# A change to a kernel

A Trainium2 kernel in Tile. Each change is traced through the code before it is run; then its result is given, and at the end why.

## The inputs

From the reference program:

~~~python
D_MODEL = 1024
BATCH = 1
SEQ = 1024
DEPTH = 1
DEC_BATCH = 8
DEC_SEQ = 4
PAST_LEN = 1024
PAGE_SIZE = 128
D_CONV = D_MODEL
CONV_WIDTH = 3
HEAD_DIM = 64
HEADS_PER_GROUP = 8
DILATED_GROUPS = ((128, 1), (512, 4), (2048, 16))
N_GROUPS = 3
D_ATT = HEADS_PER_GROUP * HEAD_DIM
D_QKV = N_GROUPS * D_ATT
D_FF = 4 * D_MODEL
N_BUCKETS = 32
MAX_DISTANCE = 2048
BLOCK = 128
N_MOD = 6
RMS_EPS = 1e-6
ATT_SCALE = HEAD_DIM ** -0.5
PROJ_SIZES = (D_CONV, D_CONV, D_CONV, D_QKV, D_QKV, D_QKV, D_MODEL, D_MODEL)
D_PROJ = 3 * D_CONV + 3 * D_QKV + 2 * D_MODEL
kernel_name = "gated_conv_dilated_swa_hybrid_step"
_drawn_inputs = setup_inputs
def setup_inputs(seed: int = 0) -> dict:
    key = jax.random.key(seed)
    ks = jax.random.split(key, 32)
    f32 = jnp.float32
    def nrm(k, shape, scale=1.0):
        return jax.random.normal(k, shape, f32) * scale
    wb = [min(w, PAST_LEN) for (w, _) in DILATED_GROUPS]
    kv = lambda kk, n: nrm(kk, (DEPTH, DEC_BATCH, n, HEADS_PER_GROUP, HEAD_DIM))
    return {
        "x_prompt": nrm(ks[0], (BATCH, SEQ, D_MODEL)),
        "x_sample": nrm(ks[1], (DEC_BATCH, DEC_SEQ, D_MODEL)),
        "c_prompt": nrm(ks[2], (BATCH, D_MODEL)),
        "c_sample": nrm(ks[3], (DEC_BATCH, D_MODEL)),
        "state_conv": nrm(ks[4], (DEPTH, DEC_BATCH, CONV_WIDTH - 1, D_CONV)),
        "cache_k1": kv(ks[5], wb[0]),
        "cache_v1": kv(ks[6], wb[0]),
        "cache_k2": kv(ks[7], wb[1]),
        "cache_v2": kv(ks[8], wb[1]),
        "cache_k3": kv(ks[9], wb[2]),
        "cache_v3": kv(ks[10], wb[2]),
        "rel_bias": nrm(ks[11], (N_BUCKETS, N_GROUPS * HEADS_PER_GROUP), 0.5),
        "norm1_g": 1.0 + nrm(ks[12], (DEPTH, D_MODEL), 0.02),
        "norm2_g": 1.0 + nrm(ks[13], (DEPTH, D_MODEL), 0.02),
        "w_ada": nrm(ks[14], (DEPTH, D_MODEL, N_MOD * D_MODEL), 0.5 * D_MODEL ** -0.5),
        "b_ada": nrm(ks[15], (DEPTH, N_MOD * D_MODEL), 0.02),
        "w_in": nrm(ks[16], (DEPTH, D_MODEL, D_PROJ), D_MODEL ** -0.5),
        "conv_w": nrm(ks[17], (DEPTH, CONV_WIDTH, D_CONV), CONV_WIDTH ** -0.5),
        "q_norm_g": 1.0 + nrm(ks[18], (DEPTH, HEAD_DIM), 0.02),
        "k_norm_g": 1.0 + nrm(ks[19], (DEPTH, HEAD_DIM), 0.02),
        "w_conv_out": nrm(ks[20], (DEPTH, D_CONV, D_MODEL), D_CONV ** -0.5),
        "w_attn_out": nrm(ks[21], (DEPTH, D_ATT, D_MODEL), D_ATT ** -0.5),
        "w_o": nrm(ks[22], (DEPTH, D_MODEL, D_MODEL), D_MODEL ** -0.5),
        "w_mlp_in": nrm(ks[23], (DEPTH, D_MODEL, D_FF), D_MODEL ** -0.5),
        "w_mlp_out": nrm(ks[24], (DEPTH, D_FF, D_MODEL), D_FF ** -0.5),
    }
def setup_inputs(seed=0):
    import zlib
    import numpy as np
    out = dict(_drawn_inputs(seed))
    spreads = {}
    factors = {'rel_bias': 5.202, 'norm2_g': 6.183, 'q_norm_g': 26.903, 'k_norm_g': 7.802}
    for name, (base, spread) in spreads.items():
        noise = np.random.default_rng([zlib.crc32(name.encode()), seed]).standard_normal(out[name].shape)
        drawn = base * np.exp(spread * noise) if base else spread * noise
        out[name] = __import__('jax').numpy.asarray(drawn.astype(out[name].dtype))
    for name, factor in factors.items():
        out[name] = (out[name] * factor).astype(out[name].dtype)
    return out
~~~

## The kernel

This version passes the check below. Parts that the changes do not touch are left out, as marked.

~~~python
from collections import deque
from contextlib import ExitStack
import numpy as np
import concourse.bass as bass
import concourse.tile as tile
from concourse import mybir
F32 = mybir.dt.float32
F32R = mybir.dt.float32r
AF = mybir.ActivationFunctionType
ALU = mybir.AluOpType
AX = mybir.AxisListType
PSUM = bass.MemoryType.PSUM
DRAM = bass.MemoryType.DRAM
P = 128
T = 1056
NP = 1024
CH = 352
NCH = 3
KD = 8
NPC2 = NP - 2 * CH
NB = 8
NT = 4
HD = 64
EPS = 1e-6
NEG = -1.0e30
LOW = -3.0e38
RW = 383
DIL = (1, 4, 16)
NBLK = 8
class Trunk:
    def __init__(self, ctx, tc, t):
        self.tc, self.nc, self.t = tc, tc.nc, t
        pool = lambda **kw: ctx.enter_context(tc.tile_pool(**kw))
        self.cp = pool(name="const", bufs=1)
        self.pg = pool(name="pages", bufs=36)
        self.ck = pool(name="chunks", bufs=8)
        self.wp = pool(name="weights", bufs=3)
        self.sm = pool(name="small", bufs=3)
        self.pp = pool(name="psum", bufs=1, space=PSUM)
        self.dp = pool(name="scratch", bufs=1, space=DRAM)
        self.bg = deque()
        self.paced = deque()
        self.pause = 0
        self.credit = 0.0
        self.rate = 0.0
        self.items = deque()
        self.bias = None
        self.done = False
        self.work = 0.0
        self.later = []
        self.act_load = 0.0
        self.dve_load = 0.0
    def page(self, name, shape=(P, T), dt=F32):
        return self.pg.tile(list(shape), dt, name=name, tag="pg")
    def chunk(self, name, shape=(P, CH), dt=F32):
        return self.ck.tile(list(shape), dt, name=name, tag="ck")
    def bank(self, tag):
        tag = {"ada": "s"}.get(tag, tag)
        bufs = {"g": 3, "s": 2}.get(tag, 1)
        return self.pp.tile([P, 512], F32, name="ps_" + tag, tag="ps_" + tag, bufs=bufs)
    def evac(self, out, in_):
        n = 1
        for d in in_.shape[1:]:
            n *= d
        a, d = 0.2 + n / 1120.0, 0.12 + n / 960.0
        if self.act_load + a <= self.dve_load + d:
            self.act_load += a
            self.nc.scalar.copy(out, in_)
        else:
            self.dve_load += d
            self.nc.vector.tensor_copy(out, in_)
    def slot(self):
        due = [f for n, f in self.later if n <= 1]
        self.later = [(n - 1, f) for n, f in self.later if n > 1]
        for f in due:
            f()
        self.credit = min(self.credit + self.rate, 2 * self.rate) if self.bg else 0.0
        before = self.credit
        while self.bg and self.credit > 0:
            try:
                cost = next(self.bg[0])
                if cost is None:
                    break
                self.credit -= cost
            except StopIteration:
                self.bg.popleft()
        self.work = max(0.0, self.work - (before - self.credit))
        self.pause -= 1
        while self.paced and self.pause <= 0:
            try:
                self.pause += next(self.paced[0])
            except StopIteration:
                self.paced.popleft()
    def flush_later(self):
        while self.later:
            due = [f for n, f in self.later if n <= 1]
            self.later = [(n - 1, f) for n, f in self.later if n > 1]
            for f in due:
                f()
    def flush_bg(self):
        while self.bg:
            for _ in self.bg.popleft():
                pass
    def split(self, hi, lo, src, n, hi_on="act", lo_on="dve"):
        nc = self.nc
        if hi_on == "act":
            nc.scalar.copy(hi, src)
        else:
            nc.vector.tensor_copy(hi, src)
        eng = nc.vector if lo_on == "dve" else nc.gpsimd
        eng.tensor_tensor(out=lo, in0=src, in1=hi.bitcast(F32), op=ALU.subtract)
    def plan_weights(self, srcs):
        self.srcs = srcs
        self.raw, self.wt = {}, {}
        self.nload = self.nprep = 0
    def load_to(self, i):
        while self.nload <= min(i, len(self.srcs) - 1):
            w = self.wp.tile([P, 1024], F32, name="wraw", tag="wraw", bufs=2)
            self.nc.sync.dma_start(out=w, in_=self.srcs[self.nload])
            self.raw[self.nload] = w
            self.nload += 1
    def prep_to(self, i):
        while self.nprep <= min(i, len(self.srcs) - 1):
            self.load_to(self.nprep)
            w = self.raw.pop(self.nprep)
            hi = self.wp.tile([P, 1024], F32R, name="whi", tag="whi", bufs=3)
            lo = self.wp.tile([P, 1024], F32R, name="wlo", tag="wlo", bufs=3)
            for s in (slice(0, 512), slice(512, 1024)):
                self.split(hi[:, s], lo[:, s], w[:, s], 512)
            self.wt[self.nprep] = (hi, lo)
            self.nprep += 1
            self.load_to(self.nprep + 1)
    def gemm(self, ps, w, blocks, ops):
        hi, lo = w
        seq = []
        for b, (xh, xl) in zip(blocks, ops):
            s = slice(b * P, (b + 1) * P)
            seq += [(hi[:, s], xh), (hi[:, s], xl), (lo[:, s], xh)]
        n = len(seq)
        for i, (a, x) in enumerate(seq):
            if i == n // 2 and n > 12:
                self.slot()
            self.nc.tensor.matmul(ps, a, x, start=(i == 0), stop=(i == n - 1))
    def sumsq_mm(self, ss, ones, sqh, sql, start, stop):
        self.nc.tensor.matmul(ss, ones, sqh, start=start, stop=False)
        self.nc.tensor.matmul(ss, ones, sql, start=False, stop=stop)
    def neg_rstd(self, out, ss, tmp, r0, eps_ap, eps):
        self.rstd_a(ss, tmp, r0, eps_ap)
        self.rstd_b(out, ss, tmp, r0, eps)
    def rstd_a(self, ss, tmp, r0, eps_ap):
        nc = self.nc
        nc.scalar.activation(tmp, ss, AF.Ln, bias=eps_ap)
        nc.scalar.activation(r0, tmp, AF.Exp, scale=-0.5)
        nc.scalar.activation(tmp, r0, AF.Square, scale=float(0.5 ** 0.5))
    def rstd_b(self, out, ss, tmp, r0, eps):
        nc = self.nc
        nc.vector.scalar_tensor_tensor(out=tmp, in0=ss, scalar=eps, in1=tmp, op0=ALU.add, op1=ALU.mult)
        nc.vector.scalar_tensor_tensor(out=out, in0=tmp, scalar=1.5, in1=r0, op0=ALU.subtract, op1=ALU.mult)
    def modulate(self, k, c, src, r, mul_t, add_t, hi, lo):
        nc = self.nc
        y = self.chunk("y_mod")
        if r is not None:
            nc.vector.tensor_tensor(out=y, in0=src, in1=r, op=ALU.mult)
            src = y
        n = NPC2 if c == 2 else CH
        if k % 2:
            nc.scalar.activation(y[:, :n], src[:, :n], AF.Identity, bias=add_t[:, k, 0:1], scale=mul_t[:, k, 0:1])
        else:
            nc.vector.tensor_scalar(y[:, :n], src[:, :n], mul_t[:, k, 0:1], add_t[:, k, 0:1], op0=ALU.mult, op1=ALU.add)
        if c == 2:
            v, w = (a[:, n:CH].rearrange("p (b t) -> p b t", t=NT) for a in (y, src))
            for a, tt, op in ((w, mul_t, ALU.mult), (v, add_t, ALU.add)):
                nc.vector.tensor_tensor(
                    out=v, in0=a, in1=tt[:, k, 1:9].unsqueeze(2).to_broadcast([P, NB, NT]), op=op)
        self.split(hi, lo, y, CH, lo_on="pool" if k % 2 else "dve")
    def start(self):
        nc, t = self.nc, self.t
        c = self.cp
        self.cT = c.tile([P, KD, 32], F32, name="cT")
        nc.sync.dma_start(out=self.cT, in_=t["cT"])
        xp = [self.page("x") for _ in range(KD)]
        def load_x(ch):
            s = slice(ch * CH, (ch + 1) * CH)
            for k in range(KD):
                nc.sync.dma_start(out=xp[k][:, s], in_=t["xT"][:, k, s])
        load_x(0)
        self.load_to(0)
        self.ident = c.tile([P, P], F32, name="ident")
        nc.scalar.dma_start(out=self.ident, in_=t["ident"])
        blk = c.tile([P, P], F32, name="blk")
        nc.scalar.dma_start(out=blk, in_=t["blk"])
        vec = c.tile([P, 128], F32, name="vec")
        nc.scalar.dma_start(out=vec, in_=t["vec"])
        load_x(1)
        wada = self.ada_loads(0, range(KD))
        load_x(2)
        self.load_to(1)
        self.b_ada, self.g1, self.g2 = vec[:, 0:48], vec[:, 48:56], vec[:, 56:64]
        self.cw = vec[:, 64:88].rearrange("p (a k) -> p a k", a=3)
        eps = c.tile([P, 2], F32, name="eps")
        nc.vector.memset(eps[:, 0:1], 1024 * EPS)
        nc.vector.memset(eps[:, 1:2], 64 * EPS)
        self.eps = eps
        self.ones_r = c.tile([P, P], F32R, name="ones_r")
# ... lines 205 to 207 left out
        sig = self.chunk("sig", (P, KD * 32))
        cflat = self.cT.rearrange("p a b -> p (a b)")
        nc.scalar.activation(sig, cflat, AF.Sigmoid)
        nc.vector.tensor_tensor(out=cflat, in0=cflat, in1=sig, op=ALU.mult)
        nc.scalar.preload_act_table_set("natural_log_exp_and_others")
        self.blk_r = c.tile([P, P], F32R, name="blk_r")
        nc.vector.tensor_copy(self.blk_r, blk)
        self.qkg = c.tile([P, 2], F32, name="qkg")
        nc.vector.tensor_scalar(self.qkg[:, 0:1], vec[:, 88:89], -1.0, None, op0=ALU.mult)
        nc.vector.tensor_scalar(self.qkg[:, 1:2], vec[:, 89:90], -8.0, None, op0=ALU.mult)
        self.modT = c.tile([P, 48, 9], F32, name="modT")
        self.mul1 = c.tile([P, KD, 9], F32, name="mul1")
        def stats(ch):
            s = slice(ch * CH, (ch + 1) * CH)
            ss = self.bank("ada")[:, :CH]
            for k in range(KD):
                sq = self.chunk("sq")
                nc.scalar.activation(sq, xp[k][:, s], AF.Square)
                nc.tensor.matmul(ss, one, sq, start=(k == 0), stop=(k == KD - 1))
                if k % 2:
                    yield 300
            tmp, r0, r = self.chunk("ln"), self.chunk("r0"), self.chunk("r")
            self.neg_rstd(r, ss, tmp, r0, eps[:, 0:1], 1024 * EPS)
            yield 300
            for k in range(KD):
                nc.vector.tensor_tensor(out=xp[k][:, s], in0=xp[k][:, s], in1=r, op=ALU.mult)
                if k % 2:
                    yield 300
        def apply(ch):
            s = slice(ch * CH, (ch + 1) * CH)
            for k in range(KD):
                self.modulate(k, ch, xp[k][:, s], None, self.mul1, self.add1, self.xh[k][:, s], self.xl[k][:, s])
                if k % 2:
                    yield 300
        def rest():
            self.load_to(2)
            yield from apply(1)
            yield from stats(2)
            yield from apply(2)
        for ch in range(2):
            for _ in stats(ch):
                pass
        self.prep_to(0)
# ... lines 251 to 255 left out
        self.xl = [self.page("xl", dt=F32R) for _ in range(KD)]
        for _ in apply(0):
            pass
        self.bg.append(rest())
    def mod_mul(self, out, t0, g):
        nc = self.nc
        nc.vector.tensor_scalar(out, self.modT[:, t0:t0 + 8, :], -32.0, -32.0, op0=ALU.mult, op1=ALU.add)
        nc.vector.tensor_tensor(out=out, in0=out, in1=g.unsqueeze(2).to_broadcast([P, KD, 9]), op=ALU.mult)
    def ada_loads(self, r, ks):
        ws = {}
        for k in ks:
            for h in range(2):
                w = self.page("wada", (P, 1024))
                self.nc.sync.dma_start(
                    out=w, in_=self.t["w_ada"][k * P:(k + 1) * P, r * 2048 + h * 1024:r * 2048 + (h + 1) * 1024])
                ws[k, h] = w
        return ws
    def ada(self, r, ws=None):
        nc = self.nc
        acc = self.bank("ada")
        for k in range(KD):
            if r and k % 4 == 0:
                ws = self.ada_loads(r, range(k, k + 4))
                yield 8
            for c in range(4):
                nc.tensor.matmul(
                    acc[32 * c:32 * c + 32, :], self.cT[:, k, :], ws[k, c // 2][:, (c % 2) * 512:(c % 2 + 1) * 512],
                    start=(k == 0), stop=(k == KD - 1), tile_position=(0, 32 * c))
            if k % 4 == 3:
                yield 1
        m = self.page("ada_m", (P, 512))
        nc.vector.tensor_copy(m, acc)
        tr = self.bank("pt")
        yield 1
        for b in range(4):
            nc.tensor.transpose(tr[:, b * P:(b + 1) * P], m[:, b * P:(b + 1) * P], self.ident)
        v = tr.rearrange("p (b c x) -> p c b x", b=4, x=32)
        for c in range(4):
            j = r * 16 + c * 4
            nc.vector.tensor_tensor(
                out=self.modT[:, j:j + 4, :], in0=v[:, c, :, 0:9],
                in1=self.b_ada[:, j:j + 4].unsqueeze(2).to_broadcast([P, 4, 9]), op=ALU.add)
        yield 1
    def bias_rows(self):
        nc, t = self.nc, self.t
        rel = self.sm.tile([32, 24], F32, name="rel", tag="rel", bufs=1)
        nc.sync.dma_start(out=rel, in_=t["rel_bias"])
        self.z = [self.dp.tile([8, P * RW], F32, name=f"z{g}") for g in range(3)]
        rows = self.dp.tile([3, 8, 384], F32, name="rows")
        mk = self.page("mk", (8, 384))
        nc.sync.dma_start(out=mk, in_=t["row_mask"])
        for g in range(3):
            oh = self.page("oh", (32, 384))
            nc.sync.dma_start(out=oh, in_=t["row_onehot"][g])
            ps = self.bank("o")
            nc.tensor.matmul(ps[0:8, 0:384], rel[:, 8 * g:8 * g + 8], oh, start=True, stop=True)
            rw = self.page("rw", (8, 384))
            nc.vector.tensor_tensor(out=rw, in0=ps[0:8, 0:384], in1=mk, op=ALU.add)
            nc.sync.dma_start(out=rows[g], in_=rw)
            yield 1000
        for g in range(3):
            src = rows[g]
            nc.sync.dma_start(
                out=self.z[g].rearrange("h (i y) -> h i y", y=RW),
                in_=src[:, 0:RW].unsqueeze(1).to_broadcast([8, P, RW]))
            yield 1000
    def load_bias(self, g, j):
        nc = self.nc
        z = self.z[g]
        W = 256 if g < 2 else 128
        b = self.page("bias", (P, 2, 256))
        if g < 2:
            for hh in range(2):
                o = (2 * j + hh) * P * RW + 127
                nc.sync.dma_start(out=b[:, hh, :], in_=bass.AP(tensor=z.tensor, offset=z.offset + o, ap=[[RW - 1, P], [1, 256]]))
        else:
            nc.gpsimd.memset(b[:, :, 0:W], NEG)
            for hh in range(2):
                for q in range(2):
                    o = (2 * j + hh) * P * RW + 255
                    nc.sync.dma_start(out=b[64 * q:64 * q + 64, hh, 64 * q:64 * q + 64],
                                      in_=bass.AP(tensor=z.tensor, offset=z.offset + o, ap=[[RW - 1, 64], [1, 64]]))
        return b
    def perm(self, page, g, c):
        n0 = c * CH
        n = NPC2 if c == 2 else CH
        if g == 0:
            return page[:, n0:n0 + n], None
        d = DIL[g]
        L = NP // d
        a0 = n0 // d
        return page[:, 0:NP].rearrange("p (r a) -> p r a", r=d)[:, :, a0:a0 + n // d], d
    def put(self, page, g, c, fn):
        n = NPC2 if c == 2 else CH
        dst, d = self.perm(page, g, c)
        if d is None:
            fn(dst, slice(0, n), None)
        else:
            fn(dst, slice(0, n), d)
        if c == 2:
            fn(page[:, NP:T], slice(n, CH), None)
    def qk_epilogue(self, is_k, g, j, c, ps, st):
# ... lines 358 to 365 left out
        self.split(sqh, sql, sq, CH, hi_on="dve")
        def stats():
            ss = self.bank("ss")[:, :CH]
            self.sumsq_mm(ss, self.blk_r, sqh, sql, True, True)
            r0 = self.chunk("r0")
            self.rstd_a(ss, sq, r0, self.eps[:, 1:2])
            self.later.append((1, lambda: scale(ss, r0)))
        def scale(ss, r0):
            self.rstd_b(r0, ss, sq, r0, 64 * EPS)
            nc.vector.scalar_tensor_tensor(
                out=qc, in0=qc, scalar=self.qkg[:, is_k:is_k + 1], in1=r0, op0=ALU.mult, op1=ALU.mult)
            if c == 2:
                self.later.append((1, finish))
# ... lines 379 to 393 left out
        def f():
            o = self.t["v_out"][g]
            if g == 1:
                self.nc.sync.dma_start(
                    out=o[j, :, 0:512].rearrange("p (r a) -> p r a", r=4),
                    in_=page[:, 0:NP].rearrange("p (r a) -> p r a", r=4)[:, :, P:2 * P])
                self.nc.sync.dma_start(out=o[j, :, 512:544], in_=page[:, NP:T])
            elif g == 0:
                self.nc.sync.dma_start(out=o[j], in_=page[:, NP - P:T])
            else:
                self.nc.sync.dma_start(out=o[j], in_=page)
        self.later.append((3, f))
    def v_epilogue(self, g, j, c, ps, st):
        if c == 0:
            st["v"] = self.page("v")
        def cp(dst, s, d):
            a = ps[:, s]
            if d is not None:
                a = a.rearrange("p (a r) -> p r a", r=d)
            self.evac(dst, a)
        self.put(st["v"], g, c, cp)
        if c == 2:
            self.store_v(g, j, st["v"])
    def conv_h(self, m, c, ps, st):
        if c == 0:
            st["h"] = self.page("h")
        self.evac(st["h"][:, c * CH:(c + 1) * CH], ps[:, :CH])
    def conv_c(self, m, c, ps, st):
        nc = self.nc
        n = NPC2 if c == 2 else CH
        if c == 0:
            st["u"] = self.page("u", (P, NP + 2))
            st["us"] = self.sm.tile([P, NB, 6], F32, name="us", tag="us", bufs=2)
# ... lines 427 to 446 left out
    def conv_b(self, m, c, ps, st):
        s = slice(c * CH, (c + 1) * CH)
        y = st["y"]
        self.nc.vector.tensor_tensor(out=y[:, s], in0=ps[:, :CH], in1=y[:, s], op=ALU.mult)
        if c == 2:
            self.later.append((2, lambda: self.nc.sync.dma_start(out=self.yb_d[m], in_=y)))
    def gate(self, i, c, ps, st):
        if c == 0:
            st["g"] = self.page("graw")
        gp = st["g"]
        self.evac(gp[:, c * CH:(c + 1) * CH], ps[:, :CH])
        if c == 2:
            self.later.append((3, lambda: self.nc.sync.dma_start(out=self.gate_d[i], in_=gp)))
    def attn_tiles(self, g):
        if g < 2:
            d = DIL[g]
            L = NP // d
# ... lines 464 to 473 left out
    def add_unit(self, g, j, q, k, v):
        u = dict(g=g, j=j, q=q, k=k, v=v, bias=self.bias, vt=None)
        tiles = self.attn_tiles(g)
        for i, tl in enumerate(tiles):
            self.items.append((u, tl, i == 0, i == len(tiles) - 1))
            self.work += 650 + 650 * tl[2]
        self.work += 1000
    def values(self, u):
        nc, v = self.nc, u["v"]
        u["vt"] = vt = self.page("vt", (P, 8, P))
        for h, tag in enumerate(("pt", "o")):
            b = self.bank(tag)
            for i in range(4):
                nc.tensor.transpose(b[:, i * P:(i + 1) * P], v[:, (4 * h + i) * P:(4 * h + i + 1) * P], self.ident)
            self.evac(vt[:, 4 * h:4 * h + 4, :], b.rearrange("p (i f) -> p i f", i=4))
            yield 450
    def sample_values(self, u):
        g, j = u["g"], u["j"]
        b = self.bank("o")
        self.nc.tensor.transpose(b[0:32, 0:P], u["v"][:, NP:T], self.ident)
        self.evac(self.vnew[32 * g:32 * g + 32, j * P:(j + 1) * P], b[0:32, 0:P])
    def attention(self):
        st = {}
        s1 = s2 = None
        while True:
            it = self.items.popleft() if self.items and not self.paced else None
            if it is None and s1 is None and s2 is None:
                if self.done:
                    return
                yield None
                continue
            if it is not None:
                if it[2]:
                    if it[0]["bias"] is None:
                        it[0]["bias"] = self.load_bias(it[0]["g"], it[0]["j"])
                    yield from self.values(it[0])
                self.att_scores(it, st)
                yield 650.0
            else:
                yield None
            if s1 is not None:
                self.att_tr(s1, st)
                yield 220.0 * s1[1][2]
            else:
                yield None
            if s2 is not None:
                self.att_pv(s2, st)
                yield 430.0 * s2[1][2]
                if s2[3]:
                    self.sample_values(s2[0])
                    yield 100.0
            s1, s2 = it, s1
    def att_scores(self, it, st):
        nc = self.nc
        u, tl = it[0], it[1]
        q, k, bias = u["q"], u["k"], u["bias"]
        q0, k0, nk, b0, _, _ = tl
        N = nk * P
        ps = [self.bank("s") for _ in range(2)]
        S = self.page("S", (P, 1024))
        ot = self.sm.tile([P, 2, 66], F32, name="ot", tag="ot", bufs=3)
        ng = self.sm.tile([P, 2], F32, name="ng", tag="ng", bufs=3)
        for x, (a, b) in enumerate((("hi", "hi"), ("hi", "lo"), ("lo", "hi"))):
            for hh in range(2):
                pr = slice(64 * hh, 64 * hh + 64)
                nc.tensor.matmul(ps[hh][:, :N], q[a][pr, q0:q0 + P], k[b][pr, k0:k0 + N], start=(x == 0), stop=(x == 2))
        for hh in range(2):
            nc.vector.tensor_tensor_reduce(
                out=S[:, hh * 256:hh * 256 + N], in0=ps[hh][:, :N], in1=bias[:, hh, b0:b0 + N],
                scale=1.0, scalar=LOW, op0=ALU.add, op1=ALU.max, accum_out=ot[:, hh, 64:65])
        nc.vector.tensor_scalar(ng, ot[:, :, 64], -1.0, None, op0=ALU.mult)
        for hh in range(2):
            s = S[:, hh * 256:hh * 256 + N]
            nc.scalar.activation(s, s, AF.Exp, bias=ng[:, hh:hh + 1], accum_out=ot[:, hh, 65:66])
        st[id(it)] = (S, ot)
    def att_tr(self, it, st):
        nk = it[1][2]
        S, ot = st[id(it)]
        ps = self.bank("pt")
        for hh in range(2):
            for kt in range(nk):
                c = hh * nk + kt
                self.nc.tensor.transpose(
                    ps[:, c * P:(c + 1) * P], S[:, hh * 256 + kt * P:hh * 256 + (kt + 1) * P], self.ident)
        self.evac(S[:, 512:512 + 2 * nk * P], ps[:, 0:2 * nk * P])
    def att_pv(self, it, st):
        nc = self.nc
        u, tl = it[0], it[1]
        g, j, vt = u["g"], u["j"], u["vt"]
        q0, k0, nk, _, r, qt = tl
        S, ot = st.pop(id(it))
        ps = self.bank("o")
        for hh in range(2):
            for kt in range(nk):
                c = hh * nk + kt
                nc.tensor.matmul(
                    ps[:, hh * HD:(hh + 1) * HD], S[:, 512 + c * P:512 + (c + 1) * P],
                    vt[:, k0 // P + kt, hh * HD:(hh + 1) * HD], start=(kt == 0), stop=(kt == nk - 1))
        self.evac(ot[:, :, 0:HD], ps[:, 0:P].rearrange("p (h d) -> p h d", h=2))
        o = self.o_d[g]
        cols = slice(2 * j * 66, (2 * j + 2) * 66)
        if g == 0:
            dst = o[q0:q0 + P, cols]
        elif g == 1:
            dst = o.rearrange("(a r) f -> r a f", r=4)[r, qt * P:(qt + 1) * P, cols]
        else:
            dst = o.rearrange("(a r) f -> r a f", r=16)[2 * r:2 * r + 2, :, cols]
        of = ot.rearrange("p h f -> p (h f)")
        if g == 2:
            for x in range(2):
                nc.sync.dma_start(out=dst[x], in_=of[64 * x:64 * x + 64])
        else:
            nc.sync.dma_start(out=dst, in_=of)
    def decode(self):
# ... lines 588 to 590 left out
        rel4 = self.sm.tile([P, 24], F32, name="rel4", tag="rel4", bufs=1)
# ... lines 592 to 598 left out
        bn = self.sm.tile([P, 2, 96], F32, name="bn", tag="bn", bufs=1)
# ... lines 600 to 611 left out
        W = 10
        loaded = []
        def take(n, ahead):
            while len(loaded) < min(n + ahead, len(plan)):
                shape, src = plan[len(loaded)]
                w = self.page("kv", shape)
                nc.sync.dma_start(out=w, in_=src)
                loaded.append(w)
# ... lines 620 to 639 left out
        ps = self.bank("pt")
# ... lines 641 to 643 left out
        ps = self.bank("pt")
# ... lines 645 to 653 left out
        for Q in range(2):
# ... lines 655 to 657 left out
            S = self.page("Sd", (P, 992))
# ... lines 659 to 679 left out
            mx = self.sm.tile([P, 8], F32, name="mx", tag="mx", bufs=2)
# ... lines 681 to 733 left out
    def merge(self):
        nc = self.nc
        self.oh = [self.page("oh", dt=F32R) for _ in range(4)]
        self.ol = [self.page("ol", dt=F32R) for _ in range(4)]
        def load(p):
            og = []
            for g in range(3):
                w = self.page("og", (P, 2, 528))
                nc.sync.dma_start(out=w, in_=self.o_d[g].rearrange("(i p) f -> p i f", p=P)[:, 2 * p:2 * p + 2, :])
                og.append(w)
            return og
        for j in range(4):
            self.split(self.oh[j][:, NP:T], self.ol[j][:, NP:T], self.os[:, j, :], 32)
        nxt = load(0)
        yield 4000
        for p in range(4):
            og = [w.rearrange("p i (h f) -> p (i h) f", h=8) for w in nxt]
            mm, e, s = [w[:, :, 64] for w in og], None, [w[:, :, 65] for w in og]
            wk = self.sm.tile([P, 5, 16], F32, name="wk", tag="wk", bufs=2)
            M = wk[:, 3]
# ... lines 754 to 758 left out
            for g in range(3):
                nc.vector.tensor_tensor(out=s[g], in0=wk[:, g], in1=s[g], op=ALU.mult)
            nc.vector.tensor_tensor(out=M, in0=s[0], in1=s[1], op=ALU.add)
            nc.vector.tensor_tensor(out=M, in0=M, in1=s[2], op=ALU.add)
            nc.vector.reciprocal(wk[:, 4], M)
            nc.vector.tensor_tensor(out=wk[:, 0:3], in0=wk[:, 0:3], in1=wk[:, 4:5].to_broadcast([P, 3, 16]), op=ALU.mult)
            acc = self.page("oacc", (P, 16, HD))
            for g in range(3):
                eng = nc.gpsimd if g == 1 else nc.vector
                eng.tensor_tensor(out=acc if g == 0 else og[g][:, :, 0:HD], in0=og[g][:, :, 0:HD],
                                  in1=wk[:, g].unsqueeze(2).to_broadcast([P, 16, HD]), op=ALU.mult)
            nc.gpsimd.tensor_tensor(out=og[2][:, :, 0:HD], in0=og[1][:, :, 0:HD], in1=og[2][:, :, 0:HD], op=ALU.add)
            nc.vector.tensor_tensor(out=acc, in0=acc, in1=og[2][:, :, 0:HD], op=ALU.add)
            if p < 3:
                nxt = load(p + 1)
            yield 5000
            af = acc.rearrange("p (i h) d -> p i (h d)", i=2)
            for i in range(2):
                ps = self.bank("pt")
                for j in range(4):
                    nc.tensor.transpose(ps[:, j * P:(j + 1) * P], af[:, i, j * P:(j + 1) * P], self.ident)
                for j in range(4):
                    c0 = (2 * p + i) * P
                    self.split(self.oh[j][:, c0:c0 + P], self.ol[j][:, c0:c0 + P], ps[:, j * P:(j + 1) * P], P)
                yield 450
    def run(self):
        nc, t, c = self.nc, self.t, self.cp
        self.samp = [c.tile([P, 12, 32], F32, name=f"samp{i}") for i in range(2)]
        self.vnew = c.tile([96, 512], F32, name="vnew")
        self.uo = c.tile([P, KD, 18], F32, name="uo")
        self.os = c.tile([P, 4, 32], F32, name="os")
        self.o_d = [self.dp.tile([NP, 528], F32, name=f"o_d{g}") for g in range(3)]
        self.yb_d = self.dp.tile([KD, P, T], F32, name="yb_d")
        self.gate_d = self.dp.tile([16, P, T], F32, name="gate_d")
# ... lines 793 to 819 left out
        for b in range(NBLK):
# ... lines 821 to 823 left out
            if b + 1 < NBLK:
                ml += [("i", b + 1, x) for x in range(1, 4)]
        srcs += [t["w_mlp_in"][b * 4 + x] if kd == "i" else t["w_mlp_out"][b * 4 + x] for kd, b, x in ml]
        self.plan_weights(srcs)
        self.start()
        self.bg.append(self.bias_rows())
        self.bg.append(self.attention())
        self.paced.append(self.ada(1))
        self.paced.append(self.ada(2))
        self.rate = 700.0
        st = {}
        conv_st = {}
        pend = None
        order = [(ji, ch) for ch in range(NCH) for ji in range(3)] + [(ji, ch) for ji in range(3, len(jobs)) for ch in range(NCH)]
        for ji, ch in order:
            jb = jobs[ji]
            kd = jb[0]
            s = slice(ch * CH, (ch + 1) * CH)
            ps = self.bank("g")
            self.gemm(ps[:, :CH], self.wt[ji], range(KD),
                      [(self.xh[k][:, s], self.xl[k][:, s]) for k in range(KD)])
            if kd in "qk":
                if ch == 0:
                    st[kd] = {}
                self.qk_epilogue(int(kd == "k"), jb[1], jb[2], ch, ps, st[kd])
            elif kd == "v":
                if ch == 0:
                    st["v"] = {}
                self.v_epilogue(jb[1], jb[2], ch, ps, st["v"])
            elif kd == "g":
                if ch == 0:
                    st["g"] = {}
                self.gate(jb[1], ch, ps, st["g"])
            else:
                {"h": self.conv_h, "c": self.conv_c, "b": self.conv_b}[kd](jb[1], ch, ps, conv_st)
            if ji < 3:
                if ch == 0:
                    self.prep_to(min(ji + 1, 2))
                elif ch == 2 and ji:
                    self.prep_to(ji + 2)
            elif ch == 0:
                self.prep_to(ji + 1)
            if kd == "v" and ch == 0 and ji >= 3:
                self.bias = self.load_bias(jb[1], jb[2])
            if kd == "v" and ch == 2:
                g, j = jb[1], jb[2]
                self.add_unit(g, j, st["q"], st["k"], st["v"]["v"])
                if (g, j) == units[-1]:
                    self.done = True
                    self.bg.append(self.decode())
                    self.bg.append(self.merge())
                    self.rate = 1500.0
                else:
# ... lines 877 to 886 left out
        def conv_yb(k):
            y = self.page("yb")
            nc.sync.dma_start(out=y, in_=self.yb_d[k])
            h, l = self.page("ybh", dt=F32R), self.page("ybl", dt=F32R)
            ybh.append(h)
            ybl.append(l)
            def f():
                for ch in range(NCH):
                    s = slice(ch * CH, (ch + 1) * CH)
                    self.split(h[:, s], l[:, s], y[:, s], CH, lo_on="pool")
            self.later.append((2, f))
        def sig(i):
            p = self.page("sg")
            nc.sync.dma_start(out=p, in_=self.gate_d[i])
            self.later.append((3, lambda: nc.scalar.activation(p, p, AF.Sigmoid)))
            return p
# ... lines 903 to 928 left out
        for ch in range(NCH):
# ... lines 930 to 960 left out
        self.mul2 = c.tile([P, KD, 9], F32, name="mul2")
# ... lines 962 to 967 left out
        for ch in range(NCH):
# ... lines 969 to 971 left out
            for m in range(8):
                i = base + ch * 8 + m
                self.prep_to(i + 1)
                ps = self.bank("g")
                self.gemm(ps[:, :CH], self.wt.pop(i), range(KD), [(mixh[k, ch], mixl[k, ch]) for k in range(KD)])
                self.residual(x1[m], ps, gate1, m, ch)
                sq, sqh, sql = self.chunk("sq"), self.chunk("sqh", dt=F32R), self.chunk("sql", dt=F32R)
                nc.scalar.activation(sq, x1[m][:, s], AF.Square)
                self.split(sqh, sql, sq, CH, hi_on="dve", lo_on="pool")
                def f(ss=ss, sqh=sqh, sql=sql, m=m):
                    self.sumsq_mm(ss, self.ones_r, sqh, sql, m == 0, m == KD - 1)
                self.later.append((2, f))
                self.slot()
            def tail(ch=ch, s=s, ss=ss):
                yield 1
                tmp, r0, r = self.chunk("ln"), self.chunk("r0"), self.chunk("r")
                self.neg_rstd(r, ss, tmp, r0, self.eps[:, 0:1], 1024 * EPS)
                for k in range(KD):
                    i = ch * KD + k
                    if i % 3 == 0:
                        x2p[:] = [self.page("x2h", (P, 3, CH), F32R), self.page("x2l", (P, 3, CH), F32R)]
                    x2h[k, ch], x2l[k, ch] = x2p[0][:, i % 3], x2p[1][:, i % 3]
                    self.modulate(k, ch, x1[k][:, s], r, self.mul2, add2, x2h[k, ch], x2l[k, ch])
                    yield 500
            self.later.append((2, lambda tail=tail: self.bg.append(tail())))
            for m in range(KD):
                mixh.pop((m, ch))
                mixl.pop((m, ch))
        base += 24
        hid = {}
        def mlp_in(i, b, x, chs, ahead=1):
            m = b * 4 + x
            if chs[0] == 0:
                hid[m] = (self.page("hh", dt=F32R), self.page("hl", dt=F32R))
            hh, hl = hid[m]
            for ch in chs:
                s = slice(ch * CH, (ch + 1) * CH)
                ps = self.bank("g")
                self.gemm(ps[:, :CH], self.wt[i], range(KD), [(x2h[k, ch], x2l[k, ch]) for k in range(KD)])
                y = self.chunk("rl")
                nc.scalar.activation(y, ps[:, :CH], AF.Relu)
                nc.scalar.activation(y, y, AF.Square)
                self.split(hh[:, s], hl[:, s], y, CH, hi_on="dve", lo_on="dve")
                if ch == chs[0]:
                    self.prep_to(i + ahead)
                self.slot()
            if chs[-1] == 2:
                self.wt.pop(i)
        def mlp_out(i, b, x):
            for y in range(2):
                m = 2 * x + y
                for ch in range(NCH):
# ... lines 1024 to 1027 left out
                    self.residual(x1[m], ps, gate2, m, ch)
                    if ch == 0 and y == 0:
                        self.prep_to(i + 1)
                    self.slot()
# ... lines 1032 to 1036 left out
                    hid.pop(b * 4 + k)
        for x in range(3):
            mlp_in(base + x, 0, x, [0, 1], int(x < 2))
        self.flush_bg()
        for x in range(3):
            mlp_in(base + x, 0, x, [2], 1 + int(x > 0))
        for i, (kd, b, x) in enumerate(ml):
            if i < 3:
                continue
            for _ in range(2):
                f = next(copies, None)
            if kd == "i":
                mlp_in(base + i, b, x, [0, 1, 2])
            else:
# ... lines 1051 to 1053 left out
    def residual(self, x, ps, gate, m, c):
# ... lines 1055 to 1059 left out
        if c == 2:
            tmp = self.sm.tile([P, NB, NT], F32, name="rs", tag="rs", bufs=2)
# ... lines 1062 to 1066 left out
    def cache_copies(self):
        t = self.t
        for a, b in (("k1T", "sk1"), ("v1", "sv1"), ("k2T", "sk2"), ("v2", "sv2"), ("k3T", "sk3"), ("v3", "sv3")):
            for i in range(NB):
                self.nc.sync.dma_start(out=t[b][i], in_=t[a][i])
                yield
def _bucket(dist):
    d = np.asarray(dist, np.int64)
    ratio = np.maximum(d, 1).astype(np.float32) / np.float32(16)
    large = 16 + (np.log(ratio).astype(np.float32) / np.float32(np.log(2048 / 16)) * np.float32(16)).astype(np.int32)
    return np.where(d < 16, d, np.minimum(large, 31))
def _constants():
    f = np.float32
    c = {"ident": np.eye(P, dtype=f)}
    blk = np.zeros((P, P), f)
    blk[:64, :64] = 1
    blk[64:, 64:] = 1
    c["blk"] = blk
    y = np.arange(384)
    off = 255 - y
    ok = (off >= 0) & (off <= 128)
    oh = np.zeros((3, 32, 384), f)
    for g, d in enumerate(DIL):
        b = _bucket(np.clip(off, 0, 128) * d)
        oh[g, b[ok], y[ok]] = 1
    c["row_onehot"] = oh
    c["row_mask"] = np.broadcast_to(np.where(ok, 0, NEG).astype(f), (8, 384)).copy()
    rows = np.arange(P)
    rt = rows % NT
# ... lines 1096 to 1126 left out
    c["dec_mask_new"] = new
    return c
_IN = [
    ("xT", (P, KD, T)), ("cT", (P, KD, 32)), ("vec", (P, 128)), ("state_conv", (P, KD, NB, 2)), ("rel_bias", (32, 24)),
    ("rel4", (P, 24)), ("w_ada", (1024, 6144)), ("w_in", (76, P, 1024)), ("w_conv_out", (8, P, 1024)),
    ("w_attn_out", (4, P, 1024)), ("w_o", (8, P, 1024)), ("w_mlp_in", (32, P, 1024)), ("w_mlp_out", (32, P, 1024)),
    ("k1T", (NB, P, 4, 128)), ("k2T", (NB, P, 4, 512)), ("k3T", (NB, P, 4, 1024)),
    ("v1", (NB, 128, 512)), ("v2", (NB, P, 4, 512)), ("v3", (NB, 1024, 512)),
    ("ident", (P, P)), ("blk", (P, P)), ("row_onehot", (3, 32, 384)), ("row_mask", (8, 384)),
    ("dec_lmask", (P, P)), ("dec_onehot", (P, 992)), ("dec_mask", (P, 992)), ("dec_mask_new", (P, 2, 96)),
]
_OUT = [
    ("yT", (P, KD, T)), ("u_out", (P, KD, 18)),
    ("k_out0", (4, P, 160)), ("k_out1", (4, P, 544)), ("k_out2", (4, P, T)),
    ("v_out0", (4, P, 160)), ("v_out1", (4, P, 544)), ("v_out2", (4, P, T)),
    ("sk1", (NB, P, 4, 128)), ("sv1", (NB, 128, 512)), ("sk2", (NB, P, 4, 512)), ("sv2", (NB, P, 4, 512)),
    ("sk3", (NB, P, 4, 1024)), ("sv3", (NB, 1024, 512)),
]
def _slabs(w, mt):
    k, m = w.shape[0] // P, w.shape[1] // P
    a = w.reshape(k, P, m, P).transpose(2, 1, 0, 3)
    if mt > 1:
        a = a.reshape(m // mt, mt, P, k, P).transpose(0, 2, 1, 3, 4)
    return a.reshape(m // mt, P, mt * k * P)
def _layout(i):
# ... lines 1152 to 1158 left out
    cc[1:9] = i["c_sample"].reshape(8, 1024)
    d["cT"] = cc.T.reshape(KD, P, 32).transpose(1, 0, 2)
    vec = np.zeros((P, 128), f)
    vec[:, 0:48] = i["b_ada"].reshape(48, P).T
    vec[:, 48:56] = i["norm1_g"].reshape(KD, P).T
    vec[:, 56:64] = i["norm2_g"].reshape(KD, P).T
    vec[:, 64:88] = i["conv_w"].reshape(3 * KD, P).T
    vec[:, 88] = np.tile(i["q_norm_g"].reshape(HD), 2)
    vec[:, 89] = np.tile(i["k_norm_g"].reshape(HD), 2)
    d["vec"] = vec
    d["state_conv"] = i["state_conv"].reshape(NB, 2, KD, P).transpose(3, 2, 0, 1)
    d["rel_bias"] = i["rel_bias"]
    d["rel4"] = np.tile(i["rel_bias"], (4, 1))
    d["w_ada"] = i["w_ada"][0]
    d["w_in"] = _slabs(i["w_in"][0], 1)
# ... lines 1174 to 1179 left out
    def kT(a):
        return a.reshape(NB, -1, 4, P).transpose(0, 3, 2, 1)
    k2 = i["cache_k2"].reshape(NB, 128, 4, 512).transpose(0, 2, 1, 3)
    k3 = i["cache_k3"].reshape(NB, 64, 16, 512).transpose(0, 2, 1, 3)
# ... lines 1184 to 1219 left out
def build(tc, t):
    t = dict(t)
    for n in "kv":
        t[n + "_out"] = [t.pop(f"{n}_out{g}") for g in range(3)]
    with ExitStack() as ctx:
        k = Trunk(ctx, tc, t)
        with tc.manual_schedule():
            k.run()
def kernel(**inputs):
# ... lines 1229 to 1233 left out
    for name, shape in _IN:
        t[name] = nc.dram_tensor("in_" + name, shape, F32, kind="ExternalInput").ap()
    for name, shape in _OUT:
        t[name] = nc.dram_tensor("out_" + name, shape, F32, kind="ExternalOutput").ap()
# ... lines 1238 to 1242 left out
~~~

## The check

Each version is built for the chip and then run in the instruction-level simulator with its race detector on. The run must end, and the outputs must be finite and agree with the reference within bounds. A version can fail by a data race, a semaphore race, a deadlock, NaN or inf, wrong values, a read of memory that it has not written, or a refusal by the build. The simulator fills memory that was never written with NaN and refuses most reads of bytes that still belong to an earlier tile. Tile gives a tile its slot at its first write; tiles of one tag take their slots in the order in which the code first writes them, while other ready work may be reordered; a deadlock over slots is found when the kernel is built. The race detector takes semaphore waits and drains, with what follows from them, as order. Queue order serves between TensorE's matmuls and transposes, except in the row-tile case below; on another engine it does not order a compute instruction's write after an earlier compute instruction's read, whatever the distance. It also counts as data races, when nothing orders them, two engines on one PSUM bank and 32-partition quadrant, reads included; two matmuls from different row tiles of one tiling mode into one bank and quadrant; and two Pool instructions in which different Q7 cores both read or both write the same 16 partitions, the cores being counted from each operand's start partition. A wait on an engine's compute instruction covers its earlier compute instructions. Most reads of SBUF or PSUM bytes last written under another tensor's name are refused, padding included.

## Change 1, to the kernel above

~~~diff
--- before.py
+++ after.py
@@ -195,6 +195,7 @@
         wada = self.ada_loads(0, range(KD))
         load_x(2)
         self.load_to(1)
+        self.bias_loads()
         self.b_ada, self.g1, self.g2 = vec[:, 0:48], vec[:, 48:56], vec[:, 56:64]
         self.cw = vec[:, 64:88].rearrange("p (a k) -> p a k", a=3)
         eps = c.tile([P, 2], F32, name="eps")
@@ -242,6 +243,8 @@
         def rest():
             self.load_to(2)
             yield from apply(1)
+            yield None
+            yield None
             yield from stats(2)
             yield from apply(2)
         for ch in range(2):
@@ -296,19 +299,24 @@
                 out=self.modT[:, j:j + 4, :], in0=v[:, c, :, 0:9],
                 in1=self.b_ada[:, j:j + 4].unsqueeze(2).to_broadcast([P, 4, 9]), op=ALU.add)
         yield 1
+    def bias_loads(self):
+        nc, t = self.nc, self.t
+        rel = self.sm.tile([96, 24], F32, name="rel", tag="rel", bufs=1)
+        nc.sync.dma_start(out=rel, in_=t["rel4"][0:96])
+        mk = self.page("mk", (8, 384))
+        nc.sync.dma_start(out=mk, in_=t["row_mask"])
+        oh = self.page("oh", (96, 384))
+        nc.sync.dma_start(out=oh, in_=t["row_onehot"])
+        self.bias_in = rel, mk, oh
     def bias_rows(self):
-        nc, t = self.nc, self.t
-        rel = self.sm.tile([32, 24], F32, name="rel", tag="rel", bufs=1)
-        nc.sync.dma_start(out=rel, in_=t["rel_bias"])
+        nc = self.nc
+        rel, mk, oh = self.bias_in
         self.z = [self.dp.tile([8, P * RW], F32, name=f"z{g}") for g in range(3)]
         rows = self.dp.tile([3, 8, 384], F32, name="rows")
-        mk = self.page("mk", (8, 384))
-        nc.sync.dma_start(out=mk, in_=t["row_mask"])
         for g in range(3):
-            oh = self.page("oh", (32, 384))
-            nc.sync.dma_start(out=oh, in_=t["row_onehot"][g])
             ps = self.bank("o")
-            nc.tensor.matmul(ps[0:8, 0:384], rel[:, 8 * g:8 * g + 8], oh, start=True, stop=True)
+            nc.tensor.matmul(ps[0:8, 0:384], rel[32 * g:32 * g + 32, 8 * g:8 * g + 8], oh[32 * g:32 * g + 32, :],
+                             start=True, stop=True)
             rw = self.page("rw", (8, 384))
             nc.vector.tensor_tensor(out=rw, in0=ps[0:8, 0:384], in1=mk, op=ALU.add)
             nc.sync.dma_start(out=rows[g], in_=rw)
@@ -494,9 +502,13 @@
         self.evac(self.vnew[32 * g:32 * g + 32, j * P:(j + 1) * P], b[0:32, 0:P])
     def attention(self):
         st = {}
-        s1 = s2 = None
+        s1 = s2 = last = None
         while True:
             it = self.items.popleft() if self.items and not self.paced else None
+            if last is not None:
+                self.sample_values(last)
+                last = None
+                yield 100.0
             if it is None and s1 is None and s2 is None:
                 if self.done:
                     return
@@ -520,8 +532,7 @@
                 self.att_pv(s2, st)
                 yield 430.0 * s2[1][2]
                 if s2[3]:
-                    self.sample_values(s2[0])
-                    yield 100.0
+                    last = s2[0]
             s1, s2 = it, s1
     def att_scores(self, it, st):
         nc = self.nc
@@ -744,6 +755,17 @@
             return og
         for j in range(4):
             self.split(self.oh[j][:, NP:T], self.ol[j][:, NP:T], self.os[:, j, :], 32)
+        def turn(acc, p):
+            af = acc.rearrange("p (i h) d -> p i (h d)", i=2)
+            for i in range(2):
+                ps = self.bank("pt")
+                for j in range(4):
+                    nc.tensor.transpose(ps[:, j * P:(j + 1) * P], af[:, i, j * P:(j + 1) * P], self.ident)
+                for j in range(4):
+                    c0 = (2 * p + i) * P
+                    self.split(self.oh[j][:, c0:c0 + P], self.ol[j][:, c0:c0 + P], ps[:, j * P:(j + 1) * P], P)
+                yield 1500
+        prev = None
         nxt = load(0)
         yield 4000
         for p in range(4):
@@ -767,20 +789,16 @@
                 eng = nc.gpsimd if g == 1 else nc.vector
                 eng.tensor_tensor(out=acc if g == 0 else og[g][:, :, 0:HD], in0=og[g][:, :, 0:HD],
                                   in1=wk[:, g].unsqueeze(2).to_broadcast([P, 16, HD]), op=ALU.mult)
-            nc.gpsimd.tensor_tensor(out=og[2][:, :, 0:HD], in0=og[1][:, :, 0:HD], in1=og[2][:, :, 0:HD], op=ALU.add)
-            nc.vector.tensor_tensor(out=acc, in0=acc, in1=og[2][:, :, 0:HD], op=ALU.add)
+            for g in (2, 1):
+                nc.vector.tensor_tensor(out=acc, in0=acc, in1=og[g][:, :, 0:HD], op=ALU.add)
             if p < 3:
                 nxt = load(p + 1)
-            yield 5000
-            af = acc.rearrange("p (i h) d -> p i (h d)", i=2)
-            for i in range(2):
-                ps = self.bank("pt")
-                for j in range(4):
-                    nc.tensor.transpose(ps[:, j * P:(j + 1) * P], af[:, i, j * P:(j + 1) * P], self.ident)
-                for j in range(4):
-                    c0 = (2 * p + i) * P
-                    self.split(self.oh[j][:, c0:c0 + P], self.ol[j][:, c0:c0 + P], ps[:, j * P:(j + 1) * P], P)
-                yield 450
+            yield 3000
+            if prev is not None:
+                yield from turn(prev, p - 1)
+            prev = acc
+        yield 4000
+        yield from turn(prev, 3)
     def run(self):
         nc, t, c = self.nc, self.t, self.cp
         self.samp = [c.tile([P, 12, 32], F32, name=f"samp{i}") for i in range(2)]
@@ -863,7 +881,7 @@
                     self.prep_to(ji + 2)
             elif ch == 0:
                 self.prep_to(ji + 1)
-            if kd == "v" and ch == 0 and ji >= 3:
+            if kd == "k" and ch == 0 and ji >= 3:
                 self.bias = self.load_bias(jb[1], jb[2])
             if kd == "v" and ch == 2:
                 g, j = jb[1], jb[2]
@@ -980,7 +998,7 @@
                 self.split(sqh, sql, sq, CH, hi_on="dve", lo_on="pool")
                 def f(ss=ss, sqh=sqh, sql=sql, m=m):
                     self.sumsq_mm(ss, self.ones_r, sqh, sql, m == 0, m == KD - 1)
-                self.later.append((2, f))
+                self.later.append((3, f))
                 self.slot()
             def tail(ch=ch, s=s, ss=ss):
                 yield 1
@@ -993,7 +1011,7 @@
                     x2h[k, ch], x2l[k, ch] = x2p[0][:, i % 3], x2p[1][:, i % 3]
                     self.modulate(k, ch, x1[k][:, s], r, self.mul2, add2, x2h[k, ch], x2l[k, ch])
                     yield 500
-            self.later.append((2, lambda tail=tail: self.bg.append(tail())))
+            self.later.append((3, lambda tail=tail: self.bg.append(tail())))
             for m in range(KD):
                 mixh.pop((m, ch))
                 mixl.pop((m, ch))
@@ -1089,7 +1107,7 @@
     for g, d in enumerate(DIL):
         b = _bucket(np.clip(off, 0, 128) * d)
         oh[g, b[ok], y[ok]] = 1
-    c["row_onehot"] = oh
+    c["row_onehot"] = oh.reshape(96, 384)
     c["row_mask"] = np.broadcast_to(np.where(ok, 0, NEG).astype(f), (8, 384)).copy()
     rows = np.arange(P)
     rt = rows % NT
@@ -1127,12 +1145,12 @@
     c["dec_mask_new"] = new
     return c
 _IN = [
-    ("xT", (P, KD, T)), ("cT", (P, KD, 32)), ("vec", (P, 128)), ("state_conv", (P, KD, NB, 2)), ("rel_bias", (32, 24)),
+    ("xT", (P, KD, T)), ("cT", (P, KD, 32)), ("vec", (P, 128)), ("state_conv", (P, KD, NB, 2)),
     ("rel4", (P, 24)), ("w_ada", (1024, 6144)), ("w_in", (76, P, 1024)), ("w_conv_out", (8, P, 1024)),
     ("w_attn_out", (4, P, 1024)), ("w_o", (8, P, 1024)), ("w_mlp_in", (32, P, 1024)), ("w_mlp_out", (32, P, 1024)),
     ("k1T", (NB, P, 4, 128)), ("k2T", (NB, P, 4, 512)), ("k3T", (NB, P, 4, 1024)),
     ("v1", (NB, 128, 512)), ("v2", (NB, P, 4, 512)), ("v3", (NB, 1024, 512)),
-    ("ident", (P, P)), ("blk", (P, P)), ("row_onehot", (3, 32, 384)), ("row_mask", (8, 384)),
+    ("ident", (P, P)), ("blk", (P, P)), ("row_onehot", (96, 384)), ("row_mask", (8, 384)),
     ("dec_lmask", (P, P)), ("dec_onehot", (P, 992)), ("dec_mask", (P, 992)), ("dec_mask_new", (P, 2, 96)),
 ]
 _OUT = [
@@ -1167,7 +1185,6 @@
     vec[:, 89] = np.tile(i["k_norm_g"].reshape(HD), 2)
     d["vec"] = vec
     d["state_conv"] = i["state_conv"].reshape(NB, 2, KD, P).transpose(3, 2, 0, 1)
-    d["rel_bias"] = i["rel_bias"]
     d["rel4"] = np.tile(i["rel_bias"], (4, 1))
     d["w_ada"] = i["w_ada"][0]
     d["w_in"] = _slabs(i["w_in"][0], 1)
~~~

### Trace

1. The hunks in order.
 - `start`: calls `self.bias_loads()` after `load_to(1)`; tags "pg" and "rel", sync queue.
 - `rest()`: two `yield None` between `apply(1)` and `stats(2)`.
 - `bias_loads`/`bias_rows`: rel [96,24], oh [96,384] and mk are loaded in `start`; the matmul uses rows 32g to 32g+31, bank "o".
 - `attention`: `sample_values` moves past the next pop, through `last`.
 - `merge`: `turn` runs one pair late; the Pool add becomes a second DVE add.
 - Main loop: `load_bias` at the k job instead of v.
 - Norm loop: delays 2 become 3 for sumsq and tail.
 - Host: row_onehot becomes (96,384), rel_bias is removed.

2. Bias operands. Row 32g+b of oh is the old `oh[g][b]`. `np.tile(rel_bias,(4,1))` puts rel_bias[b] at row 32g+b, and the slice 0:96 lies inside 128 rows. K=32 starts at partitions 0, 32 and 64, which are legal row tiles; N=384 fits one bank. All 96 rows of both tiles are written by DMA before the matmuls.

3. Do row tiles 0, 32 and 64 collide in the one "o" bank? The Trainium skill's PSUM page says different row tiles may not write one bank together. Each g takes a new "o" tile (bufs=1), so g=1's matmul waits until the DVE add reading g=0's tile is finished. That add itself waited for g=0's matmul, so `in0=ps[0:8, 0:384]` closes this.

4. Do the two None yields let a gemm read chunk 2 too early? `gemm` calls `slot` once. One slot per gemm would give 6×700=4200 before (0,2), against 17 yields of 300, so the passing code must have at least two; the end slot is presumably in the lines left out after `else:`. With two: slot 1 makes three yields (credit −200). Slot 2 makes the fourth and meets None (200). Slot 3 meets None (900). Slot 4 is capped at 1400 and makes five of `stats(2)`. Slot 5 makes two. Slot 6 makes the last two plus one of `apply(2)`. Slot 7 makes two. Slot 8 finishes. Twelve slots precede (0,2), so the data is written in time.

5. Is z written before the earlier `load_bias`? `bias_rows` makes six yields of 1000 from slot 8 on, the last near slot 15. A k job with ji≥3 comes after nine gemms, at slot 19 or later. The first unit keeps bias None and loads it inside `attention`, after `bias_rows` in `bg`. Closed.

6. Page slots, 36 of tag "pg". How many are live early? `xp` holds 8. `xl` holds 8, and `xh`, made in left-out lines but indexed the same way for 8 k, holds 8: 24. The `wada` pages of round 0 are released by `ada(0)`. New: mk and oh are written in `start` and read only in `bias_rows`, which stands behind `rest()` in `bg` and begins at slot 8. That makes 26.

7. At slot 1, `self.pause` goes from 0 to −1, so `paced` runs `ada(1)`: `ada_loads(r, range(k, k + 4))` writes 8 pages, then `yield 8`. The total is 34. Their matmuls come no earlier than slot 9.

8. Which jobs come first? The guard `ji >= 3` beside `kd == "v"`, and the fallback `if it[0]["bias"] is None`, indicate that jobs 0 to 2 are q, k and v. Their first page writes come at ch=0. For q and k the lines are partly left out, but `scale` updates `qc` in place and only `c == 2` queues `finish`, so the values persist over three chunks. Six long-lived chunks beside the scratch would not suit the 8-slot chunk pool, so at least one page each is inferred. q makes 35, k makes 36, and `st["v"] = self.page("v")` would be the 37th. Before the change the same place held 35.

9. Can slot 37 come free before it is needed? Candidates: an `xp` page needs its last read in `apply(2)`; by step 4 that begins at slot 6, traced after `v_epilogue` of (2,0), which lies between slots 5 and 6. mk and oh go from slot 8 on; the new `wada` pages at slot 9 or later; `xh`, `xl`, q and k much later. Nothing traced earlier releases a page.

10. On which engine does v's first write stand? `evac` with n=352: ACT adds 0.514, DVE 0.487. If it is the first evac, 0.514 ≤ 0.487 is false, so DVE. If q and k used evac, q goes to DVE, k to ACT, and v compares 1.028 with 0.973, so DVE again. The write waits for a page whose earliest release is the `tensor_scalar` of `apply(2)`, k=0, on DVE and later in trace order. The VectorE queue is strict FIFO, and `tc.manual_schedule()` appears to keep the written order. DVE would then wait for itself.

11. Could the slot 9 matmuls free a `wada` page instead? PE first meets q's chunk 1 statistics, if those deferred matmuls are due by then; they need DVE splits traced after the blocked write. That delay is in left-out lines, so this escape is not certainly shut, but it looks shut. If other ready DVE work may pass the blocked write, `apply(2)` frees `xp[0]` and the build succeeds.

12. `attention`: the sample reads `u["v"]` before the done check, so nothing is lost at the normal end. Could `it = None`, then `yield 100.0`, straddle the last `add_unit` and return with items queued? That needs the pipe to be drained at exactly that slot; it is possible but narrow, and the rate lines are left out.

13. `merge`: `turn(prev, p - 1)` and finally `turn(prev, 3)` cover columns 0 to 1023. The second DVE add, which reads og[1], waits for Pool's og[1] product through Tile. The cost grows from 27600 to 32000; the consumer's flush is in left-out lines.

14. Delay 3: f(7) runs at the second slot of the next chunk, tail joins `bg` at the third and reads ss there (the cost of 1 leaves credit), and the next f(0) runs at the fourth. Chunks: two pending, three new, r and one y make 7 of 8. For ch=2 the tail joins `bg` long before `flush_bg`. Closed.

15. Weighing: values, bank order and the delays hold. The likeliest fault is the page pool at v's first write: 37 live against 36, with the release behind it on the same engine. It rests on an inferred page per q and k and on the scheduler keeping DVE order. A slot deadlock at build is forecast, with a pass if the scheduler lets `apply(2)` go ahead.

Verdict before the run: it deadlocks (chance of passing: 40 in 100).

### Result

The version deadlocked.

~~~text
DeadlockException: Deadlock detected!
Tile wraw_500 (needed by I-501, InstDMACopy from kernel.py::119) is waiting for a slot of tag 'wraw' (without tag= or offset=, a tile's tag is its name) of pool 'weights' (bufs=2); all of that tag's slots are held by wraw_275, wraw_451.
Tile kn_486 (needed by I-491, InstTensorCopy from kernel.py::373) is waiting for a slot of tag 'pg' of pool 'pages' (bufs=36); all of that tag's slots are held by mk_165, oh_167, one_173, qn_437, wada_409, wada_411, wada_413, wada_415, wada_417, wada_419, wada_421, wada_423, x_89, x_90, x_91, x_92, x_93, x_94, x_95, x_96, xh_323, xh_324, xh_325, xh_326, xh_327, xh_328, xh_329, xh_330, xl_331, xl_332, xl_333, xl_334, xl_335, xl_336, xl_337, xl_338.
If the tiles on a line above must be live at the same time, raise bufs= for their tag or give some of them another tag.
  line 1255, in kernel: with tile.TileContext(nc) as tc:
~~~

## Trying a fix

Steps 6 to 10 found this fault. Its 36 holders include `one_173`, missed there, so the wait falls at `kn_486`. `mk_165` and `oh_167` are the added holders. Without them, k and v fill 35 and 36; they must be written after `apply(2)` frees `x_89` to `x_96`.

~~~diff
--- before.py
+++ after.py
@@ -196,5 +196,4 @@
         load_x(2)
         self.load_to(1)
-        self.bias_loads()
         self.b_ada, self.g1, self.g2 = vec[:, 0:48], vec[:, 48:56], vec[:, 56:64]
         self.cw = vec[:, 64:88].rearrange("p (a k) -> p a k", a=3)
@@ -248,4 +247,6 @@
             yield from stats(2)
             yield from apply(2)
+            self.bias_loads()
+            yield None
         for ch in range(2):
             for _ in stats(ch):
~~~

Without `mk` and `oh`, 34 pages are held before k, so k and v fit. Once `apply(2)` is traced, the eight x pages are free for both loads. The new None moves the first `bias_rows` yield to slot 9, but by step 4's credits the sixth still falls at slot 15, before `load_bias`. The remaining risk is a later page shortage from the earlier bias tile or the delayed `acc` in `merge`, with the lines left out unseen. Chance of passing: 77 in 100.

The patched version passed the check.

The pass shows that the new place for the two loads is enough; the patched version was not run on a chip. "k and v fill 35 and 36" counts `one` as still held at v's first write: by step 4's walk its last printed read, at slot 4, comes before that write, so v would make 35. The patch cures the fault. It gives up the loads in `start`: they now come one slot before the first bias matmul. "they must be written after `apply(2)`" is too strong: delaying round 1 of `wada` would also lower the count. Slots 9 and 15 rest on step 4's inferred slots; no run tested the added None alone.

## Why change 1 failed

The rule is that tiles of one tag share its `bufs` slots until their release. It comes from the message and the code. A first write that finds all slots held therefore deadlocks the build when no release can be reached without that write.

Before the change, `mk` and `oh` were first written inside `bias_rows`, behind `rest()` in `bg`. By then `apply(2)` had been traced, and the last reads of the eight x pages stood earlier in the code. That placing left slots for k's and v's first writes. The patched version restores the same order.

On a chip. The build stops while the instructions are being ordered, so no program exists and nothing reaches a chip.

The trace in hindsight. Of the deciding steps, 10's idea holds one write earlier: a first write finds every slot held, and the releases stand behind it. False:
- Step 6, "That makes 26": 27 with `one`, which `stats` reads though its tile is in left-out lines.
- Step 7, "The total is 34": 35; "no earlier than slot 9": 7 minus seven decrements is 0 at slot 8. Steps 9 and 11 repeat 9.
- Step 8, "q makes 35, k makes 36": with `one` they make 36 and 37, so k's page, not v's, was the first without a slot.
- Step 9, "Nothing traced earlier releases a page": by step 4's walk the last printed read of `one` is at slot 4, before v's write, though after k's.
- Step 10, the release at "the `tensor_scalar` of `apply(2)`, k=0": for `c == 2`, `modulate` reads the x page once more in a later `tensor_tensor`, also on DVE. For k's write the nearest later release is that of `one`, read last by a matmul; the message shows it still held, and the printed lines do not show all that kept it.
- Steps 10 and 15 put the block at v's first write; the message puts it at k's.

Pages for q and k and slots per gemm were inferred. The deadlock settles step 11's escape for k's write only: none. The patched version leaves the `attention` lines of step 12 as they were and passed, so that doubt did not come true in this schedule.

To carry over. When loads move earlier but their readers stay behind queued work, count every live tile of that tag at each next first write, including tiles known only by their use, and, where they exceed `bufs`, check that a release precedes it in code order or can be reached without that write.
